# A change to a kernel

A Trainium2 kernel in raw Bass. Each change is traced through the code before it is run; then its result is given, and at the end why.

## The inputs

From the reference program:

~~~python
D_MODEL = 1024
BATCH = 1
SEQ = 2048
DEPTH = 1
GRID_W = 64
CTX_LEN = 256
N_HEADS = 8
N_KV_HEADS = 2
HEAD_DIM = 64
WINDOW = 128
BLOCK = 128
ROPE_BASE = 10000.0
M_HEADS = 4
M_DIM = 128
CHUNK = 128
CONV_W = 3
ATT_WIDTH = N_HEADS * HEAD_DIM
KV_WIDTH = N_KV_HEADS * HEAD_DIM
M_WIDTH = M_HEADS * M_DIM
MIX_WIDTH = ATT_WIDTH + M_WIDTH
IN_SPLITS = (ATT_WIDTH, KV_WIDTH, KV_WIDTH, M_WIDTH, M_WIDTH, M_WIDTH, M_WIDTH, 4 * M_HEADS)
IN_COLS = sum(IN_SPLITS)
N_EXPERTS = 16
EXPERT_FF = 512
CAPACITY = 2
EPS = 1e-6
NEG = -1e30
f32 = jnp.float32
D_MIX = D_MODEL
ATTN_HEADS = 4
QK_NOPE_DIM = 128
QK_ROPE_DIM = 64
QK_HEAD_DIM = QK_NOPE_DIM + QK_ROPE_DIM
V_HEAD_DIM = 128
ATTN_WIDTH = ATTN_HEADS * V_HEAD_DIM
Q_LORA_RANK = 256
KV_LORA_RANK = 128
ROPE_THETA = 10000.0
Q_BLOCK = 128
LRU_WIDTH = D_MIX - ATTN_WIDTH
LRU_HEADS = 4
LRU_BLOCK = LRU_WIDTH // LRU_HEADS
CONV_WIDTH = 4
LRU_C = 8.0
IN_PROJ_WIDTH = Q_LORA_RANK + KV_LORA_RANK + QK_ROPE_DIM + 2 * LRU_WIDTH
def setup_inputs(seed=0):
    out = dict(first_inputs(seed))
    for name, value in second_inputs(seed + 1).items():
        if name != "x":
            out[name + "_2"] = value
    return out
def setup_inputs(seed=0):
    import zlib
    import numpy as np
    out = dict(_drawn_inputs(seed))
    spreads = {}
    factors = {'norm1_w': 5.118,
     'norm2_w': 6.051,
     'q_norm_w': 8.0,
     'k_norm_w': 8.0,
     'sink': 8.0,
     'mlstm_norm_w': 5.51,
     'norm1_g_2': 3.895,
     'q_a_norm_2': 8.0,
     'kv_a_norm_2': 11.626,
     'q_norm_2': 8.0,
     'k_norm_2': 8.0,
     'lru_ba_2': 64.0,
     'lru_bx_2': 48.728,
     'attn_out_norm_2': 31.2,
     'lru_out_norm_2': 28.024,
     'b_router_group_2': 38.792,
     'b_router_expert_2': 45.272,
     'conv_b_2': 8.0,
     'norm2_g_2': 8.0}
    for name, (base, spread) in spreads.items():
        noise = np.random.default_rng([zlib.crc32(name.encode()), seed]).standard_normal(out[name].shape)
        drawn = base * np.exp(spread * noise) if base else spread * noise
        out[name] = __import__('jax').numpy.asarray(drawn.astype(out[name].dtype))
    for name, factor in factors.items():
        out[name] = (out[name] * factor).astype(out[name].dtype)
    return out
~~~

## The kernel

This version passes the check below. Parts that the changes do not touch are left out, as marked.

~~~python
from contextlib import ExitStack
import concourse.bass as bass
import numpy as np
from concourse import mybir
F32 = mybir.dt.float32
BF16 = mybir.dt.bfloat16
I32 = mybir.dt.int32
U32 = mybir.dt.uint32
ALU = mybir.AluOpType
ACT = mybir.ActivationFunctionType
AX = mybir.AxisListType.X
P = 128
D = 1024
KD = D // P
SEQ = 2048
CTX = 256
ROWS = CTX + SEQ
# ... lines 18 to 20 left out
HEADS, KV_HEADS, HEAD = 8, 2, 64
ATT_W, KV_W = HEADS * HEAD, KV_HEADS * HEAD
M_HEADS, M_DIM = 4, 128
M_W = M_HEADS * M_DIM
FM_COLS = 1024
TM1 = [(0, 512), (512, 256), (1792, 512), (2304, 272), (2576, 256)]
TM1_W = sum(n for _, n in TM1)
# ... lines 28 to 36 left out
class Chain:
    def __init__(self, engine, sem, turn=0, per=0, first=0):
        self.engine, self.sem, self.base, self.n = engine, sem, turn * per + first, 0
    def done(self, ins):
        ins.then_inc(self.sem, 1)
        self.n += 1
        self.engine.wait_ge(self.sem, self.base + self.n)
class Stage:
    def __init__(self, nc, name):
        self.nc, self.name, self.stack, self.sems = nc, name, ExitStack(), []
# ... lines 47 to 53 left out
    def sb(self, name, shape, dt=F32):
        return self.stack.enter_context(self.nc.sbuf_tensor(f"{self.name}_{name}", shape, dt))
    def ps(self, name, shape, dt=F32):
        return self.stack.enter_context(self.nc.psum_tensor(f"{self.name}_{name}", shape, dt))
# ... lines 58 to 62 left out
def constants(nc, K):
    K["ident"] = nc.alloc_sbuf_tensor("ident", [P, P], F32)
    K["ones"] = nc.alloc_sbuf_tensor("ones", [P, P], F32)
    K["tri_le"] = nc.alloc_sbuf_tensor("tri_le", [P, P], F32)
    K["tri_ge"] = nc.alloc_sbuf_tensor("tri_ge", [P, P], F32)
    K["eps"] = nc.alloc_sbuf_tensor("eps", [P, 1], F32)
# ... lines 69 to 83 left out
class Modulation:
# ... lines 85 to 96 left out
        self.s, self.K, self.NV, self.vectors, self.rows_out = s, K, NV, vectors, rows_out
# ... lines 98 to 106 left out
        self.small_in, self.silued = s.sem("mod_small_in"), s.sem("mod_silued")
        self.landed = [s.sem(f"mod_landed{j}") for j in range(self.BUFS)]
        self.made, self.added, self.turned = s.sem("mod_made"), s.sem("mod_added"), s.sem("mod_turned")
# ... lines 110 to 123 left out
    def load(self, sp, n):
        if n >= self.BUFS:
            sp.wait_ge(self.made, n // self.ACROSS - 1)
        j = n % self.BUFS
        sp.dma_start(self.w[:, j, :, :], self.w_view[:, :, n * BANK:(n + 1) * BANK]).then_inc(self.landed[j], 16)
# ... lines 129 to 145 left out
    def add(self, dve, g):
        dve.wait_ge(self.made, g + 1)
        dve.tensor_tensor(self.row[:, g, :], self.banks[g % len(self.banks)], self.b[:, g, :], ALU.add
                          ).then_inc(self.added, 1)
# ... lines 150 to 170 left out
    def put(self, sp):
        sp.wait_ge(self.added, self.TURNS)
        out = self.rows_out.rearrange("(a g j c) -> a j g c", a=1, j=self.ACROSS, c=BANK)
        for j in range(self.ACROSS):
# ... lines 175 to 197 stand in the diff
def first_modulation(nc, K, results, c, vectors, w_mod, b_mod, norm1, first_weights):
    A, Q = Modulation.ACROSS, Modulation.QUAD
    NV = len(vectors)
    cols, scale1 = results[0], results[1]
    with Stage(nc, "mod1") as s:
# ... lines 203 to 207 left out
        psT = s.ps("psT", [P, BANK])
        landed = [s.sem(f"landed{k}") for k in range(0, KD, 2)]
        names = ("cleared", "small_in", "silued", "made", "added", "turned", "copied", "scaled")
        cleared, small_in, silued, made, added, turned, copied, scaled = (s.sem(n) for n in names)
# ... lines 212 to 266 left out
        self.A, self.Q = Modulation.ACROSS, Modulation.QUAD
# ... lines 268 to 282 left out
    def load(self, sp, g, r, passed):
        if r or not isinstance(g, int) or g > 1:
            sp.wait_ge(self.made, g * 2 - 2 + r)
            sp.sem_inc(passed, 1)
        sp.dma_start(self.w[:, :], self.w_mod[bass.ds(g * P - P, P), (1 + r) * self.A * BANK:(2 + r) * self.A * BANK]
                     ).then_inc(self.landed, 16)
    def choose_c(self, pool, g, par):
        if not isinstance(g, int) or g > 2:
            pool.wait_ge(self.made, g * 2 - 4)
        pool.tensor_copy(self.cb[:, par, :], self.c[:, bass.ds(g - 1, 1), :].rearrange("p k v -> p (k v)")).then_inc(self.c_ready, 1)
    def product(self, pe, g, r, par, bank):
        pe.wait_ge(self.c_ready, g)
        pe.wait_ge(self.landed, g * 32 - 16 + 16 * r)
        for j in range(self.A):
            mm = pe.matmul(bank[j * self.Q:(j + 1) * self.Q, :], self.cb[:, par, :], self.w[:, j * BANK:(j + 1) * BANK],
                           start=True, stop=True, tile_position=(0, j * self.Q))
        mm.then_inc(self.made, 1)
    def add(self, dve, g, r, bank):
        if isinstance(g, int) and g == 1:
            dve.wait_ge(self.small_in, self.SMALL)
        else:
            dve.wait_ge(self.added, g * 2 - 3 + r)
        dve.wait_ge(self.made, g * 2 - 1 + r)
        dve.tensor_tensor(self.row[:, r, :], self.row[:, r, :], bank, ALU.add).then_inc(self.added, 1)
# ... lines 307 to 328 left out
def first_projection(nc, K, groups, first_weights, late_mod, rope, q_norm, k_norm, taps, tm_out, qT_out, kT_out, conv_out, tm_k,
                     gate_rows):
    TB, G, D2 = 2, 256, M_DIM
    w, x, x_landed = first_weights.w, first_weights.x, first_weights.x_landed
    n_cols, fm_lo, tm_chunks = w.shape[2], 768, TM1
    H, W, KEEP = HEADS + KV_HEADS, ATT_W + KV_W, ATT_W + 128
    NF, NC = FM_COLS // P, len(tm_chunks)
    NT = TB * NC
    U, NB = NF + NT, 3
    MOD_AFTER = (NF + 4, NF + 8)
    L = G + 2
    total = sum(g[1] for g in groups)
    Q_UNITS = M_W // P
# ... lines 342 to 349 stand in the diff
        sq = s.sb("sq", [P, D])
        st = s.sb("st", [P, TB, 3])
        hT = s.sb("hT", [P, 2, KD, G])
        fm = s.sb("fm", [P, 2, NF, L])
        tm = s.sb("tm", [P, TB, TM1_W])
        wt = s.sb("wt", [P, W])
        cs = s.sb("cs", [P, 2, TB, 64])
        qsq = s.sb("qsq", [P, TB, W])
        qst = s.sb("qst", [P, TB, 3, H])
        t = s.sb("t", [P, 4, W // 2])
        o = s.sb("o", [P, TB, W])
        oT = s.sb("oT", [P, TB, 4, P])
        okT = s.sb("okT", [P, TB, P])
        tap = s.sb("tap", [P, 3, NF])
        y = s.sb("y", [P, NF, G])
        kt = s.sb("kt", [P, TB, 4, P])
        psT = s.ps("psT", [P, 4, BANK])
        psU = s.ps("psU", [P, NB, BANK])
        psX = s.ps("psX", [P, BANK])
        mod = LateModulation(nc, s, *late_mod)
        fixed = s.sem("fixed")
        FIXED = 16 * (H + 1)
        cs_landed = [s.sem(f"cs_landed{j}") for j in range(2)]
        tm_stored = [s.sem(f"tm_stored{j}") for j in range(TB)]
# ... lines 374 to 380 left out
        qv = qT_out.rearrange("(g p) t -> p g t", p=P)
        cv = conv_out.rearrange("(f p) t -> p f t", p=P)
        kv = tm_k.rearrange("(t p) c -> p t c", p=P)
        def late(g, by=1):
            return not isinstance(g, int) or g >= by
        def turns(engine, body):
            at = 0
            for m, (xs, n, A, B) in enumerate(groups):
                after = None
# ... lines 390 to 403 stand in the diff
            def load(g, par, i, xs, A, B):
                for j in range(TB):
                    if late(g):
                        sp.wait_ge(turned, g * TB * 2 - TB * 2 + 2 * (j + 1))
                    sp.dma_start(x[:, j, :], xs[bass.ds(i * G + j * P, P), :]).then_inc(x_landed[j], 16)
# ... lines 409 to 425 stand in the diff
            sp.dma_start(tap[:, :, :], taps).then_inc(fixed, 16)
            mod.load_small(sp)
            turns(sp, body)
            mod.put(sp)
        @block.vector
        def _(dve):
# ... lines 432 to 442 left out
            def rotate(b, par):
# ... lines 444 to 450 left out
                for j in range(TB):
# ... lines 452 to 457 left out
                    cos = cs[:, par, j, 0:32].unsqueeze(1).to_broadcast([P, H, 32])
                    sin = cs[:, par, j, 32:64].unsqueeze(1).to_broadcast([P, H, 32])
                    tv = [t[:, q, :].rearrange("p (h d) -> p h d", d=32) for q in range(4)]
# ... lines 461 to 468 left out
                    if late(b) and j == 0:
                        dve.wait_ge(q_turned, b * 3)
                    for half, (x0, x1, op) in enumerate(((tv[0], tv[1], ALU.subtract), (tv[2], tv[3], ALU.add))):
                        c = slice(32 * half, 32 * half + 32)
                        dve.tensor_tensor(oq[:, :, :, c],
                                          x0[:, 0:HEADS, :].rearrange("p (kv g) d -> p kv g d", kv=KV_HEADS),
                                          x1[:, 0:HEADS, :].rearrange("p (kv g) d -> p kv g d", kv=KV_HEADS), op
# ... lines 476 to 493 stand in the diff
                for q in (1, 2):
                    ins = dve.scalar_tensor_tensor(out=y[:, f, :], in0=fm[:, par, f, q:q + G], scalar=tap[:, q, f:f + 1],
                                                   in1=y[:, f, :], op0=ALU.mult, op1=ALU.add)
                    if q == 1:
                        ch.done(ins)
                ins.then_inc(conved, 1)
            def body(g, par, following):
                if following:
                    norm(*following)
# ... lines 503 to 509 stand in the diff
                    for c, lo, n, at, by in chunks_of(g):
# ... lines 511 to 523 stand in the diff
            dve.tensor_scalar(wt[:, 0:ATT_W], wt[:, 0:ATT_W], -HEAD ** -0.5, None, ALU.mult).then_inc(w_ready, 1)
            dve.wait_ge(w_ready, 1)
# ... lines 526 to 535 stand in the diff
        def _(act):
            def root(g, par, i, xs, A, B):
                for j in range(TB):
                    act.wait_ge(dch, g * 2 * TB + j + 1)
                    act.activation(st[:, j, 1:2], st[:, j, 0:1], ACT.Sqrt, bias=K["eps"][:, 0:1]).then_inc(rooted, 1)
# ... lines 541 to 549 left out
            def q_root(b):
                for j in range(TB):
                    act.wait_ge(summed, b * TB + (j + 1))
                    act.activation(qst[:, j, 1, :], qst[:, j, 0, :], ACT.Sqrt, scale=1.0 / HEAD, bias=K["eps"][:, 0:1]
                                   ).then_inc(q_rooted, 1)
            def q_keep(b):
                if late(b):
                    act.wait_ge(q_stored, b * 48)
                for j in range(TB):
                    act.wait_ge(q_turned, b * 3 + (j + 1))
# ... lines 560 to 570 stand in the diff
                act.wait_ge(k_turned, b * TB + (j + 1))
                act.activation(kt[:, j, :, :], psX[:, :].rearrange("p (h d) -> p h d", h=4), ACT.Copy).then_inc(k_kept, 1)
            def body(g, par, following):
                if following and late(g):
# ... lines 575 to 591 stand in the diff
                    q_keep(g - 1)
                    gate_conv(g - 1)
            root(*first)
# ... lines 595 to 614 stand in the diff
                        if late(g):
                            pe.wait_ge(hT_ready, g * TB * 2 - TB * 2 + 2 * j + h + 1)
                        for k in range(4 * h, 4 * h + 4):
# ... lines 618 to 620 left out
            def turn_q(b, part):
                pe.wait_ge(rotated, b * (4 * TB) + (4 * TB if part == 2 else 4 * (part + 1)))
# ... lines 623 to 633 left out
            def turn_k(b, j, q_done):
                pe.wait_ge(silued, b + 1)
                if j:
                    pe.wait_ge(k_kept, b * TB + j)
                else:
                    pe.wait_ge(q_kept, q_done * 3)
                    if not isinstance(b, int) or b > 0:
                        pe.wait_ge(k_kept, b * TB)
                for h in range(4):
                    mm = pe.transpose(psX[:, h * P:(h + 1) * P], y[:, 4 + h, j * P:(j + 1) * P], K["ident"][:, :])
# ... lines 644 to 650 stand in the diff
                    for c, lo, n, at, by in chunks_of(g):
                        columns[NF + j * NC + c] = (j, lo, n)
# ... lines 653 to 666 stand in the diff
                    if same_bank:
                        if same_bank[-1] < NF:
                            pe.wait_ge(fm_kept, g * NF + same_bank[-1] + 1)
                        else:
                            pe.wait_ge(tm_kept, g * NT + same_bank[-1] - NF + 1)
                    elif late(g):
                        pe.wait_ge(tm_kept, g * NT)
                    for k in range(KD):
                        if u < NF:
                            mm = pe.matmul(psU[:, u % NB, 0:G], w[:, k, fm_lo + u * P:fm_lo + (u + 1) * P],
                                           hT[:, par, k, :], start=(k == 0), stop=(k == KD - 1))
                        else:
                            j, lo, n = columns[u]
# ... lines 680 to 707 stand in the diff
            pool.memset(fm[:, :, :, :], 0.0).then_inc(zeroed, 1)
# ... lines 709 to 733 stand in the diff
                if late(g):
                    put_q(g - 1)
                put_tm(g, 1)
                if late(g):
                    put_y(g - 1)
# ... lines 739 to 752 stand in the diff
        self.k_rows, self.v_rows = tm_k, tm1[:, 768:768 + M_W]
        self.kk = stack.enter_context(nc.sbuf_tensor("ml_kk", [P, self.n, M_HEADS, M_DIM], F32))
        self.v = stack.enter_context(nc.sbuf_tensor("ml_v", [P, self.n, M_HEADS, M_DIM + 1], F32))
        self.landed = nc.alloc_semaphore("ml_kv_landed")
        self.ALL = self.n * 32
    def load(self, sp, c):
        for tile, rows in ((self.kk, self.k_rows), (self.v, self.v_rows)):
            sp.dma_start(tile[:, bass.ds(c, 1), :, 0:M_DIM].rearrange("p c h d -> p (c h) d"),
                         rows[bass.ds(c * P, P), :].rearrange("p (h d) -> p h d", h=M_HEADS)).then_inc(self.landed, 16)
def window_attention(nc, K, tm1, qT, kT, sink, att_out, chunk_rows):
# ... lines 763 to 766 left out
    G = HEADS // KV_HEADS
    LO = BANK - SPAN
# ... lines 769 to 771 left out
        ident = s.sb("ident", [P, P], BF16)
# ... lines 773 to 791 left out
        landed = [s.sem(f"landed{j}") for j in range(2)]
# ... lines 793 to 799 left out
        qv = qT.rearrange("(g p) t -> p g t", p=P)
        vv = tm1.rearrange("(t p) c -> p t c", p=P)
        ov = att_out.rearrange("(g p) t -> p g t", p=P)
        def late(n, by):
            return not isinstance(n, int) or n >= by
# ... lines 805 to 843 left out
            pool.tensor_copy(ident[:, :], K["ident"][:, :]).then_inc(fill, 1)
# ... lines 845 to 911 left out
            def body(n, j):
                for g in range(G):
                    pe.wait_ge(exped, n * 2 * G + 2 * g + 2)
                    following(n, j, g, scores)
                    turn(n, j, g)
                    if late(n, 1):
                        for c in ((0,), (1,), (2,), (3, 4))[g]:
                            mix(n - 1, 1 - j, c)
# ... lines 920 to 1013 left out
    NC, H = ROWS // P, M_HEADS
    W = NC * H
# ... lines 1016 to 1121 left out
                dve.tensor_scalar(dg[:, d, :], K["ident"][0:W, 0:W], pm[:, d, P - 1:P], None, ALU.mult).then_inc(scanned, 1)
# ... lines 1123 to 1149 left out
    NC = ROWS // P
    SKIP = CTX // P
    H = M_HEADS
# ... lines 1153 to 1159 left out
        ident = s.sb("ident", [P, P], BF16)
# ... lines 1161 to 1166 left out
        wk = s.sb("wk", [P, 2, H, P])
# ... lines 1168 to 1380 left out
    NT = SEQ // P
# ... lines 1382 to 1385 left out
        wr = s.sb("wr", [P, KD, n_logits])
# ... lines 1387 to 1401 left out
        psX = s.ps("psX", [P, BANK])
        psL = s.ps("psL", [P, BANK])
        nw_landed, w_landed = s.sem("nw_landed"), s.sem("w_landed")
        passed = s.sem("passed")
        mix_landed = [s.sem(f"mix_landed{j}") for j in range(2)]
        direct_landed = [s.sem(f"direct_landed{j}") for j in range(2)]
        x_landed = [s.sem(f"x_landed{j}") for j in range(2)]
# ... lines 1409 to 1505 left out
            def body(n, j):
                if there(n):
                    rest(n, j)
                if there(n + 2):
                    norm(n + 2, j)
# ... lines 1511 to 1581 left out
            def body(n, j):
                if there(n + 1):
                    product(n + 1, 1 - j)
                if there(n + 2):
                    turn(n + 2, j)
                if there(n - 1):
                    route(n - 1)
                if there(n):
                    turn_xn(n, j)
# ... lines 1591 to 1593 left out
            def body(n, j):
                if there(n):
                    r = bass.ds(n * P, P)
                    pool.wait_ge(xn_ready, n + 1)
                    pool.dma_start(x_out[r, :], xo[:, j, :]).then_inc(x_stored[j], 16)
                    pool.dma_start(xn_out[r, :], xn[:, j, :]).then_inc(x_stored[j], 16)
                if there(n - 1):
                    pool.wait_ge(lg_ready, n)
                    pool.dma_start(logits_out[bass.ds(n * P - P, P), :], lg[:, 1 - j, :]).then_inc(l_stored[1 - j], 16)
# ... lines 1603 to 1624 left out
        data = s.sb("data", [P, T, 5, E], BF16)
# ... lines 1626 to 1642 left out
        mod = Modulation(nc, s, mod_results, K, *mod_arrays, [psI[:, 0, 0, :], psM[:, :]],
                         [psI[:, 0, 1, :], psI[:, 1, 0, :], psI[:, 1, 1, :]])
# ... lines 1645 to 1809 left out
        at = s.sb("at", [P, 2, J], I32)
# ... lines 1811 to 1814 left out
        psT = s.ps("psT", [P, 2, BANK])
# ... lines 1816 to 1999 left out
    TB, G, TURNS = 2, 256, SEQ // 256
    H, LB, TAPS = A_HEADS, L_W // P, 4
    n_cols = w_in.shape[1]
    NF = FM_COLS // P
    NP = NF // 2
    U = NP + TB
    L = G + TAPS - 1
    T, F = SEQ // P, ROPE // 2
# ... lines 2008 to 2024 left out
        fm = s.sb("fm", [P, 2, NF, L])
        tm = s.sb("tm", [P, TB, TM2_W])
# ... lines 2027 to 2035 left out
        cs = s.sb("cs", [P, TB, ROPE])
# ... lines 2037 to 2052 left out
        oT = s.sb("oT", [P, TB, 12, P])
# ... lines 2054 to 2058 left out
        sp_ = s.sb("sp", [P, 6, LB])
        wg = s.sb("wg", [P, 2, LB, P])
        xc, r, ig, a, gel, lo = (s.sb(n, [P, LB, G]) for n in ("xc", "r", "ig", "a", "gel", "lo"))
        carried = s.sb("carried", [P, 2, LB])
        nrm = s.sb("nrm", [P, G])
        psT = s.ps("psT", [P, 2, BANK])
        psU = s.ps("psU", [P, 2, BANK])
        psX = s.ps("psX", [P, XB, BANK])
# ... lines 2067 to 2076 left out
        x_landed = [s.sem(f"x_landed{j}") for j in range(TB)]
# ... lines 2078 to 2084 left out
        def late(g, by=1):
            return not isinstance(g, int) or g >= by
# ... lines 2087 to 2093 left out
        last = TURNS - 1
        @block.sync
        def _(sp):
            def load(g):
                for j in range(TB):
                    if late(g):
                        sp.wait_ge(turned, g * (2 * TB) - 2 * TB + 2 * (j + 1))
                    sp.dma_start(x[:, j, :], x_in[bass.ds(g * G + j * P, P), :]).then_inc(x_landed[j], 16)
# ... lines 2102 to 2106 left out
            def body(g, par, follows):
                load_pos(g, par)
                if follows:
                    load(g + 1)
# ... lines 2111 to 2195 left out
            def edges(g, par):
                dve.wait_ge(fm_kept, g * NP + NP)
                if late(g):
                    dve.wait_ge(convolved, g * LB)
                dve.tensor_copy(fm[:, 1 - par, 0:LB, 0:TAPS - 1], fm[:, par, 0:LB, G:L]).then_inc(edged, 1)
# ... lines 2201 to 2613 left out
            def body(g, par, follows):
                if late(g, 2):
                    put_lru(g - 2)
                if late(g):
                    for j in range(TB):
                        put_v(g - 1, j)
                    for j in range(TB):
                        put_turned(g - 1, j)
# ... lines 2622 to 2633 left out
    NT = SEQ // P
    H = A_HEADS
    tile_of = [NT - 1 - n // 2 if n % 2 == 0 else n // 2 for n in range(NT)]
    groups = [-(-(t + 1) // 4) for t in tile_of]
# ... lines 2638 to 2659 left out
        landed = [s.sem(f"landed{j}") for j in range(2)]
# ... lines 2661 to 2673 left out
        before = [sum(groups[n % 2:n:2]) for n in range(NT)]
# ... lines 2675 to 2823 left out
    T, E, G = SEQ // P, EXPERTS2, GROUPS2
# ... lines 2825 to 2827 left out
        bias = s.sb("bias", [P, G + E])
# ... lines 2829 to 2847 left out
        place = s.sb("place", [P, 2, 2, T], I32)
# ... lines 2849 to 2860 left out
        (landed, dch, made, exp_in, exped, marked, counted, spread, tabled) = (s.sem(n) for n in names)
# ... lines 2862 to 2988 left out
    def __init__(self, nc, stack, w_up, w_down):
        self.w_up, self.w_down = w_up, w_down
        self.wu = stack.enter_context(nc.sbuf_tensor("moe2_wu", [P, SLOTS2, KD, 2 * FF2], F32))
        self.wd = stack.enter_context(nc.sbuf_tensor("moe2_wd", [P, SLOTS2, FF2 // P, D], F32))
        self.first = [nc.alloc_semaphore(f"moe2_first{j}") for j in range(SLOTS2)]
    def load(self, sp, e, j, landed):
        sp.dma_start(self.wu[:, j, :, :].rearrange("p k n -> p (k n)"), self.w_up[bass.ds(e, 1), :, :].rearrange("e p n -> p (e n)")
                     ).then_inc(landed, 16)
        sp.dma_start(self.wd[:, j, :, :].rearrange("p k n -> p (k n)"), self.w_down[bass.ds(e, 1), :, :].rearrange("e p n -> p (e n)")
                     ).then_inc(landed, 16)
# ... lines 2999 to 3010 left out
        at = s.sb("at", [P, XB, 1], I32)
# ... lines 3012 to 3015 left out
        psT = s.ps("psT", [P, 2, BANK])
        psD = s.ps("psD", [P, 2, BANK])
        psH = s.ps("psH", [P, BANK])
        landed = [s.sem(f"landed{j}") for j in range(WB)]
# ... lines 3020 to 3026 left out
        def late(u, by):
            return not isinstance(u, int) or u >= by
# ... lines 3029 to 3071 left out
            def body(u, j):
                if late(u, 1) and (not isinstance(u, int) or u + XB - 1 < NU):
                    gather(u + (XB - 1), (j - 1) % XB)
                if late(u, 1):
                    put(u - 1, (j - 1) % 2)
# ... lines 3077 to 3205 left out
def hybrid_blocks(nc, A, out):
    K = {}
    def scratch(name, shape, dt=F32):
        return nc.dram_tensor(name, list(shape), dt).ap()
    def columns(tile, lo, v):
        return [tile[:, lo + k, v:v + 1] for k in range(KD)]
    constants(nc, K)
    mod1, mod2 = scratch("mod1_out", [6 * D]), scratch("mod2_out", [6 * D])
    cols1, s11, s12 = mod1_results = Modulation.results(nc, "mod1", 2)
    gate_rows = nc.alloc_sbuf_tensor("gate_rows", [P, ROWS // P, 16], F32)
    def mod_row(m, n):
        return m.rearrange("(a n) -> a n", a=1)[:, n * D:(n + 1) * D]
    tm1 = scratch("tm1", [ROWS, TM1_W])
    qT, kT = scratch("qT", [4 * P, ROWS]), scratch("kT", [P, ROWS])
# ... lines 3220 to 3229 stand in the diff
    h_dirs = [scratch("h_f", [ROWS, M_W]), scratch("h_b", [ROWS, M_W])]
    gate_cols = nc.alloc_sbuf_tensor("gate_cols", [P, 5, 2, ROWS // P, M_HEADS], F32)
    neg_rows = scratch("neg_rows", [2, ROWS // P * M_HEADS, P])
# ... lines 3233 to 3286 left out
def kernel(**inputs):
# ... lines 3288 to 3317 left out
    feeds, A = {}, {}
    for n, a in arrays.items():
        a = np.ascontiguousarray(a)
        feeds[f"in_{n}"] = a
        A[n] = nc.dram_tensor(f"in_{n}", list(a.shape), mybir.dt.from_np(a.dtype), kind="ExternalInput").ap()
# ... lines 3323 to 3326 left out
~~~

## The check

Each version is built for the chip and then run in the instruction-level simulator with its race detector on. The run must end, and the outputs must be finite and agree with the reference within bounds. A version can fail by a data race, a semaphore race, a deadlock, NaN or inf, wrong values, a read of memory that it has not written, or a refusal by the build. The simulator fills memory that was never written with NaN and refuses most reads of bytes that still belong to an earlier tile. The race detector takes semaphore waits and drains, with what follows from them, as order. Queue order serves between TensorE's matmuls and transposes, except in the row-tile case below; on another engine it does not order a compute instruction's write after an earlier compute instruction's read, whatever the distance. It also counts as data races, when nothing orders them, two engines on one PSUM bank and 32-partition quadrant, reads included; two matmuls from different row tiles of one tiling mode into one bank and quadrant; and two Pool instructions in which different Q7 cores both read or both write the same 16 partitions, the cores being counted from each operand's start partition. A wait on an engine's compute instruction covers its earlier compute instructions. Most reads of SBUF or PSUM bytes last written under another tensor's name are refused, padding included.

## Change 1, to the kernel above

~~~diff
--- before.py
+++ after.py
@@ -175,23 +175,19 @@
             sp.dma_start(out[:, j, :, :], self.row[j * self.QUAD:j * self.QUAD + 1, :, :]).then_inc(self.stored, 16)
         sp.wait_ge(self.stored, 16 * self.ACROSS)
 class FirstWeights:
-    def __init__(self, nc, stack, w_in, ctx):
+    def __init__(self, nc, stack, w_in, x_rows):
         self.w = stack.enter_context(nc.sbuf_tensor("inp1_w", [P, KD, w_in.shape[1]], F32))
         self.x = stack.enter_context(nc.sbuf_tensor("inp1_x", [P, 2, D], F32))
-        self.view, self.ctx = w_in.rearrange("(k p) n -> p k n", p=P), ctx
+        self.view, self.x_rows = w_in.rearrange("(k p) n -> p k n", p=P), x_rows
         self.x_landed = [nc.alloc_semaphore(f"inp1_x_landed{j}") for j in range(2)]
-        self.key_landed, self.ctx_landed, self.rest_landed = (nc.alloc_semaphore(f"inp1_{n}_landed") for n in ("wk", "wc", "wr"))
+        self.fm_landed, self.tm_landed = nc.alloc_semaphore("inp1_fm_landed"), nc.alloc_semaphore("inp1_tm_landed")
     def load(self, sp):
         for j in range(2):
-            sp.dma_start(self.x[:, j, :], self.ctx[j * P:(j + 1) * P, :]).then_inc(self.x_landed[j], 16)
-        q_lo, k_lo, v_lo, o_lo = 768, 768 + M_W, 768 + FM_COLS, 768 + FM_COLS + M_W
-        assert ATT_W == M_W
-        for landed, lo, hi in ((self.key_landed, k_lo, v_lo), (self.ctx_landed, ATT_W, q_lo), (self.ctx_landed, v_lo, o_lo),
-                               (self.ctx_landed, o_lo, self.w.shape[2])):
-            self.load_columns(sp, landed, lo, hi)
+            sp.dma_start(self.x[:, j, :], self.x_rows[j * P:(j + 1) * P, :]).then_inc(self.x_landed[j], 16)
+        self.load_columns(sp, self.fm_landed, 768, 768 + FM_COLS)
+        self.load_columns(sp, self.tm_landed, 0, 768)
     def load_rest(self, sp):
-        for lo in (768, 0):
-            self.load_columns(sp, self.rest_landed, lo, lo + M_W)
+        self.load_columns(sp, self.tm_landed, 768 + FM_COLS, self.w.shape[2])
     def load_columns(self, sp, landed, lo, hi):
         for k in range(0, KD, 4):
             sp.dma_start(self.w[:, k:k + 4, lo:hi], self.view[:, k:k + 4, lo:hi]).then_inc(landed, 16)
@@ -342,8 +338,14 @@
     CTX_CHUNKS = {1: tm_chunks[1], 2: tm_chunks[2], 4: (n_cols - 16, 16)}
     tm_at = [sum(n for _, n in tm_chunks[:c]) for c in range(NC)]
     tm_at_ctx = {1: tm_at[1], 2: tm_at[2], 4: TM1_W - 16}
+    def is_ctx(g):
+        return isinstance(g, int) and g == total - 1
+    def place(g):
+        return 0 if is_ctx(g) else g * G + CTX
+    def tile_of(g):
+        return 0 if is_ctx(g) else g * TB + CTX // P
     def chunks_of(g):
-        if isinstance(g, int) and g == 0:
+        if is_ctx(g):
             return [(c, *CTX_CHUNKS[c], tm_at_ctx[c], by) for c, by in ((1, 2), (2, 1), (4, 2))]
         return [(c, *tm_chunks[c], tm_at[c], 1) for c in range(NC)]
     with Stage(nc, "inp1") as s:
@@ -390,14 +392,16 @@
                 if m + 1 < len(groups):
                     after = (at + n, (at + n) % 2, 0, *groups[m + 1][:1], *groups[m + 1][2:])
                 if n > 1:
-                    body(at, at % 2, (at + 1, (at + 1) % 2, 1, xs, A, B))
-                    with engine.Fori(0, (n - 2) // 2) as q:
+                    for i in range(2):
+                        body(i, i, (i + 1, 1 - i, i + 1, xs, A, B))
+                    with engine.Fori(1, n // 2 - 1) as q:
                         for r in range(2):
-                            i = q * 2 + (1 + r)
-                            body(i + at, (at + 1 + r) % 2, (i + (at + 1), (at + r) % 2, i + 1, xs, A, B))
+                            i = q * 2 + r
+                            body(i, r, (i + 1, 1 - r, i + 1, xs, A, B))
+                    body(n - 2, 0, (n - 1, 1, n - 1, xs, A, B))
                 body(at + n - 1, (at + n - 1) % 2, after)
                 at += n
-            assert all(g[1] == 1 or g[1] % 2 == 0 for g in groups)
+            assert [n % 2 for _, n, _, _ in groups] == [0, 1]
         first = (0, 0, 0, groups[0][0], *groups[0][2:])
         @block.sync
         def _(sp):
@@ -409,17 +413,17 @@
             def load_rope(g, par):
                 if late(g, 2):
                     sp.wait_ge(rotated, g * (4 * TB) - 4 * TB)
-                sp.dma_start(cs[:, par, :, :], rope[bass.ds(g * G, G), :].rearrange("(j p) d -> p j d", p=P)
+                sp.dma_start(cs[:, par, :, :], rope[bass.ds(place(g), G), :].rearrange("(j p) d -> p j d", p=P)
                              ).then_inc(cs_landed[par], 16)
             def body(g, par, following):
                 load_rope(g, par)
                 if following:
                     load(*following)
-                if late(g):
+                if not late(g):
+                    first_weights.load_rest(sp)
+                if not is_ctx(g):
                     for r in range(2):
-                        mod.load(sp, g, r, passed)
-                else:
-                    first_weights.load_rest(sp)
+                        mod.load(sp, g + 1, r, passed)
             for h in range(H):
                 sp.dma_start(wt[:, h * HEAD:(h + 1) * HEAD],
                              (q_norm if h < HEADS else k_norm).to_broadcast([P, HEAD])).then_inc(fixed, 16)
@@ -476,18 +480,49 @@
                                           ).then_inc(rotated, 1)
                         dve.tensor_tensor(ov[:, HEADS:H, c], x0[:, HEADS:H, :], x1[:, HEADS:H, :], op
                                           ).then_inc(rotated, 1)
+            def rotate_keys(b, par):
+                c = slice(ATT_W, W)
+                dve.wait_ge(tm_kept, b * NT + NT)
+                for j in range(TB):
+                    dve.tensor_tensor(qsq[:, j, c], tm[:, j, c], tm[:, j, c], ALU.mult).then_inc(squared, 1)
+                dve.wait_ge(squared, b * TB + TB)
+                for j in range(TB):
+                    dve.tensor_reduce(qst[:, j, 0, HEADS:H], qsq[:, j, c].rearrange("p (h d) -> p h d", d=HEAD), AX, ALU.add
+                                      ).then_inc(summed, 1)
+                dve.wait_ge(cs_landed[par], b * 8 + (16 - 8 * par))
+                dve.wait_ge(q_turned, b * 3)
+                ch = Chain(dve, qch, b, 4 * TB)
+                dve.wait_ge(q_rooted, b * TB + TB)
+                ch.done(dve.reciprocal(qst[:, :, 2, HEADS:H], qst[:, :, 1, HEADS:H]))
+                kv = tm[:, :, c].rearrange("p j (h d) -> p j h d", d=HEAD)
+                ch.done(dve.tensor_tensor(kv, kv, qst[:, :, 2, HEADS:H].unsqueeze(3).to_broadcast([P, TB, KV_HEADS, HEAD]), ALU.mult))
+                ch.done(dve.tensor_tensor(tm[:, :, c], tm[:, :, c], wt[:, c].unsqueeze(1).to_broadcast([P, TB, KV_W]), ALU.mult))
+                F = HEAD // 2
+                lo, hi = kv[:, :, :, 0:F], kv[:, :, :, F:HEAD]
+                cos, sin = (cs[:, par, :, q * F:(q + 1) * F].unsqueeze(2).to_broadcast([P, TB, KV_HEADS, F]) for q in range(2))
+                tv = [t[:, q, 0:TB * KV_HEADS * F].rearrange("p (j h d) -> p j h d", j=TB, h=KV_HEADS) for q in range(4)]
+                dve.tensor_tensor(tv[0], lo, cos, ALU.mult)
+                dve.tensor_tensor(tv[1], hi, sin, ALU.mult)
+                dve.tensor_tensor(tv[2], hi, cos, ALU.mult)
+                ch.done(dve.tensor_tensor(tv[3], lo, sin, ALU.mult))
+                ov = o[:, :, c].rearrange("p j (h d) -> p j h d", d=HEAD)
+                dve.tensor_tensor(ov[:, :, :, 0:F], tv[0], tv[1], ALU.subtract).then_inc(rotated, 1)
+                dve.tensor_tensor(ov[:, :, :, F:HEAD], tv[2], tv[3], ALU.add).then_inc(rotated, 1)
             def edges(b, par, ends):
-                if ends:
-                    if late(b, 2):
-                        dve.memset(fm[:, par, :, L - 1:L], 0.0).then_inc(edged, 1)
-                        dve.wait_ge(edged, b * 2 - 1)
+                if is_ctx(b):
+                    dve.memset(fm[:, par, Q_UNITS:NF, L - 1:L], 0.0).then_inc(edged, 1)
+                    dve.wait_ge(edged, b * 2 + 1)
+                elif ends:
+                    dve.memset(fm[:, par, :, L - 1:L], 0.0).then_inc(edged, 1)
+                    dve.memset(fm[:, 1 - par, Q_UNITS:NF, 0:1], 0.0).then_inc(edged, 1)
+                    dve.wait_ge(edged, b * 2 + 2)
                 else:
                     dve.tensor_copy(fm[:, par, :, L - 1:L], fm[:, 1 - par, :, 1:2]).then_inc(edged, 1)
                     dve.tensor_copy(fm[:, 1 - par, :, 0:1], fm[:, par, :, L - 2:L - 1]).then_inc(edged, 1)
-                    dve.wait_ge(edged, b * 2)
+                    dve.wait_ge(edged, b * 2 + 2)
             def convolve(b, par, f):
-                ch = Chain(dve, cch, b, 2 * NF, 2 * f)
-                if f == 0 and late(b):
+                ch = Chain(dve, cch, b, 2 * NF, 2 * f - (2 * Q_UNITS if is_ctx(b) else 0))
+                if f == (Q_UNITS if is_ctx(b) else 0) and late(b):
                     dve.wait_ge(y_stored, b * 16)
                     dve.wait_ge(k_turned, b * TB)
                 ch.done(dve.tensor_scalar(y[:, f, :], fm[:, par, f, 0:G], tap[:, 0, f:f + 1], None, ALU.mult))
@@ -503,7 +538,7 @@
                 if late(g):
                     rotate(g - 1, 1 - par)
                     dve.wait_ge(fm_kept, g * NF + NF)
-                    edges(g - 1, 1 - par, isinstance(g, int) and g == 1)
+                    edges(g - 1, 1 - par, is_ctx(g))
                 for j in range(TB):
                     if late(g):
                         dve.wait_ge(tm_stored[j], g * 16)
@@ -511,13 +546,17 @@
                         u = NF + j * NC + c
                         dve.wait_ge(unit, g * U + u + 1)
                         dve.tensor_copy(tm[:, j, at:at + n], psU[:, u % NB, 0:n]).then_inc(tm_kept, by)
-                        if late(g) and j * NC + c < NF:
+                        if is_ctx(g):
+                            at_f = NF * (j * NC + c - by + 1) // NT
+                            for f in range(at_f, NF * (j * NC + c + 1) // NT):
+                                convolve(g - 1, 1 - par, f)
+                        elif late(g) and j * NC + c < NF:
                             convolve(g - 1, 1 - par, j * NC + c)
-                        if late(g) and u in MOD_AFTER:
-                            mod.add(dve, g, MOD_AFTER.index(u), psT[:, MOD_AFTER.index(u), :])
+                        if not is_ctx(g) and u in MOD_AFTER:
+                            mod.add(dve, g + 1, MOD_AFTER.index(u), psT[:, MOD_AFTER.index(u), :])
                     dve.wait_ge(tm_kept, g * NT + (j + 1) * NC)
-                    dve.tensor_copy(gate_rows[:, bass.ds(g * TB + j, 1), 0:8], tm[:, j, TM1_W - 16:TM1_W - 8].unsqueeze(1)).then_inc(gated, 1)
-                    backward = 1 - j if not late(g) else g * (-TB) + (ROWS // P + 1 - j)
+                    dve.tensor_copy(gate_rows[:, bass.ds(tile_of(g) + j, 1), 0:8], tm[:, j, TM1_W - 16:TM1_W - 8].unsqueeze(1)).then_inc(gated, 1)
+                    backward = CTX // P - 1 - j if is_ctx(g) else g * (-TB) + (ROWS // P - 1 - j)
                     dve.tensor_copy(gate_rows[:, bass.ds(backward, 1), 8:16], tm[:, j, TM1_W - 8:TM1_W].unsqueeze(1)).then_inc(gated, 1)
             norm(*first)
             dve.wait_ge(fixed, FIXED)
@@ -526,10 +565,10 @@
             dve.wait_ge(zeroed, 2)
             turns(dve, body)
             last = total - 1
+            rotate_keys(last, last % 2)
             edges(last, last % 2, True)
-            for f in range(NF):
+            for f in range(Q_UNITS, NF):
                 convolve(last, last % 2, f)
-            rotate(last, last % 2)
             mod.finish(dve)
             dve.wait_ge(gated, 2 * TB * total)
         @block.scalar
@@ -560,11 +599,23 @@
                     act.activation(oT[:, j, :, :], psX[:, :].rearrange("p (g t) -> p g t", g=4), ACT.Copy).then_inc(q_kept, 1)
                 act.wait_ge(q_turned, b * 3 + 3)
                 act.activation(okT[:, :, :], psX[:, 0:TB * P].rearrange("p (j t) -> p j t", j=TB), ACT.Copy).then_inc(q_kept, 1)
+            def gate_ctx(b):
+                act.wait_ge(conved, b * NF + NF - Q_UNITS)
+                act.activation(y[:, Q_UNITS:NF, :], y[:, Q_UNITS:NF, :], ACT.Silu).then_inc(silued, 1)
+            def q_root_ctx(b):
+                act.wait_ge(summed, b * TB + TB)
+                act.activation(qst[:, :, 1, HEADS:H], qst[:, :, 0, HEADS:H], ACT.Sqrt, scale=1.0 / HEAD, bias=K["eps"][:, 0:1]
+                               ).then_inc(q_rooted, TB)
+            def k_keep_ctx(b):
+                act.wait_ge(q_turned, b * 3 + 1)
+                act.activation(okT[:, :, :], psX[:, 0:TB * P].rearrange("p (j t) -> p j t", j=TB), ACT.Copy).then_inc(q_kept, 1)
             def gate_conv(b):
                 act.wait_ge(conved, b * NF + NF)
                 act.activation(y[:, :, :], y[:, :, :], ACT.Silu).then_inc(silued, 1)
                 act.wait_ge(silued, b + 1)
                 act.activation(y[:, 0:4, :], y[:, 0:4, :], ACT.Copy, scale=D2 ** -0.5).then_inc(scaled, 1)
+            def K_AT(g):
+                return (Q_UNITS + 2, Q_UNITS + 3) if is_ctx(g) else (3, 5)
             def k_keep(b, j):
                 if late(b) and j == 0:
                     act.wait_ge(k_stored, b * 16)
@@ -575,17 +626,17 @@
                     root(*following)
                 if late(g, 2):
                     act.wait_ge(conved, g * NF - NF)
-                made_from = 0 if late(g) else Q_UNITS
+                made_from = Q_UNITS if is_ctx(g) else 0
                 for u in range(made_from, NF):
                     act.wait_ge(unit, g * U + u + 1)
                     act.activation(fm[:, par, u, 1:1 + G], psU[:, u % NB, 0:G], ACT.Copy
                                    ).then_inc(fm_kept, 1 if u > made_from else 1 + made_from)
-                    if u == NF - 2 and not late(g):
+                    if u == 1 and not late(g):
                         root(*following)
-                    if u == 1 and late(g):
+                    if u == made_from + 1 and late(g):
                         q_root(g - 1)
-                    if u in (3, 5) and late(g, 2):
-                        k_keep(g - 2, u // 2 - 1)
+                    if u in K_AT(g) and late(g, 2):
+                        k_keep(g - 2, K_AT(g).index(u))
                 if following:
                     evacuate(*following)
                 if late(g):
@@ -595,20 +646,21 @@
             evacuate(*first)
             act.wait_ge(zeroed, 2)
             turns(act, body)
+            last = total - 1
+            q_root_ctx(last)
             mod.keep(act, [psT[:, 2 + r, :] for r in range(2)])
-            last = total - 1
             for j in range(TB):
                 k_keep(last - 1, j)
-            gate_conv(last)
+            act.wait_ge(q_stored, 48 * last)
+            k_keep_ctx(last)
+            gate_ctx(last)
             for j in range(TB):
                 k_keep(last, j)
-            q_root(last)
-            q_keep(last)
         @block.tensor
         def _(pe):
             def turn(g, par, i, xs, A, B):
-                if late(g, 3):
-                    pe.wait_ge(mod.added, g * 2 - 4)
+                if late(g, 2):
+                    pe.wait_ge(mod.added, g * 2 - 2)
                 for j in range(TB):
                     pe.wait_ge(x_scaled, g * TB + j + 1)
                     for h in range(2):
@@ -644,7 +696,9 @@
                 mm.then_inc(k_turned, 1)
             def body(g, par, following):
                 pe.wait_ge(hT_ready, g * TB * 2 + TB * 2)
-                made_from = 0 if late(g) else Q_UNITS
+                made_from = Q_UNITS if is_ctx(g) else 0
+                K_AT = (Q_UNITS + 1, Q_UNITS + 2) if is_ctx(g) else (2, 4)
+                Q_AT = (NF + 1, NF + 2, NF + 4) if is_ctx(g) else (NF + 1, NF + 3, NF + 5)
                 stands_for = {made_from: 1 + made_from}
                 columns = {}
                 for j in range(TB):
@@ -653,14 +707,12 @@
                         stands_for[NF + j * NC + c] = by
                 made = [u for u in range(made_from, U) if u < NF or u in columns]
                 if not late(g):
-                    pe.wait_ge(first_weights.key_landed, 16 * 2)
-                elif isinstance(g, int) and g == 1:
-                    pe.wait_ge(first_weights.rest_landed, 16 * 4)
+                    pe.wait_ge(first_weights.fm_landed, 16 * 2)
                 for u in range(made_from, U):
                     if u == NF and following:
                         turn(*following)
                     if u == NF and not late(g):
-                        pe.wait_ge(first_weights.ctx_landed, 16 * 6)
+                        pe.wait_ge(first_weights.tm_landed, 16 * 4)
                     if u not in made:
                         continue
                     same_bank = [v for v in made if v < u and v % NB == u % NB]
@@ -680,28 +732,28 @@
                             mm = pe.matmul(psU[:, u % NB, 0:n], hT[:, par, k, j * P:(j + 1) * P], w[:, k, lo:lo + n],
                                            start=(k == 0), stop=(k == KD - 1))
                     mm.then_inc(unit, stands_for.get(u, 1))
-                    if u + 1 in MOD_AFTER and late(g):
+                    if u + 1 in MOD_AFTER and not is_ctx(g):
                         r = MOD_AFTER.index(u + 1)
-                        if following:
-                            pe.wait_ge(hT_ready, g * TB * 2 + TB * 4)
-                        mod.product(pe, g, r, par, psT[:, r, :])
-                    if u in (2, 4) and late(g, 2):
-                        turn_k(g - 2, u // 2 - 1, g - 1)
-                    if u in (NF + 1, NF + 3, NF + 5) and late(g):
-                        turn_q(g - 1, (u - NF) // 2)
+                        pe.wait_ge(hT_ready, g * TB * 2 + TB * 4)
+                        mod.product(pe, g + 1, r, par, psT[:, r, :])
+                    if u in K_AT and late(g, 2):
+                        turn_k(g - 2, K_AT.index(u), g - 1)
+                    if u in Q_AT and late(g):
+                        turn_q(g - 1, Q_AT.index(u))
             turn(*first)
             turns(pe, body)
             mod.turn(pe, K, [psT[:, 2 + r, :] for r in range(2)])
             last = total - 1
             for j in range(TB):
                 turn_k(last - 1, j, last)
+            pe.wait_ge(rotated, last * (4 * TB) + 2)
+            pe.wait_ge(k_kept, TB * last)
+            for j in range(TB):
+                mm = pe.transpose(psX[:, j * P:(j + 1) * P], o[:, j, ATT_W:W], K["ident"][:, :])
+            mm.then_inc(q_turned, 1)
+            pe.wait_ge(q_kept, last * 3 + 1)
             for j in range(TB):
                 turn_k(last, j, last)
-            for part in range(3):
-                turn_q_last = part
-                if part == 0:
-                    pe.wait_ge(k_kept, TB * total)
-                turn_q(last, turn_q_last)
         @block.gpsimd
         def _(pool):
             pool.memset(tm[:, :, :], 0.0).then_inc(zeroed, 1)
@@ -709,25 +761,26 @@
             def put_k(b):
                 pool.wait_ge(k_kept, b * TB + TB)
                 pool.sem_inc(passed, 1)
-                pool.dma_start(kv[:, bass.ds(b * TB, TB), :], kt[:, :, :, :].rearrange("p j h d -> p j (h d)")).then_inc(k_stored, 16)
+                pool.dma_start(kv[:, bass.ds(tile_of(b), TB), :], kt[:, :, :, :].rearrange("p j h d -> p j (h d)")).then_inc(k_stored, 16)
             def put_q(b):
                 for j in range(TB):
                     pool.wait_ge(q_kept, b * 3 + (j + 1))
                     pool.sem_inc(passed, 1)
-                    pool.dma_start(qv[:, :, bass.ds(b * G + j * P, P)], oT[:, j, :, :]).then_inc(q_stored, 16)
+                    pool.dma_start(qv[:, :, bass.ds(place(b) + j * P, P)], oT[:, j, :, :]).then_inc(q_stored, 16)
                 pool.wait_ge(q_kept, b * 3 + 3)
                 pool.sem_inc(passed, 1)
-                pool.dma_start(kT_out[:, bass.ds(b * G, G)], okT[:, :, :].rearrange("p j t -> p (j t)")).then_inc(q_stored, 16)
+                pool.dma_start(kT_out[:, bass.ds(place(b), G)], okT[:, :, :].rearrange("p j t -> p (j t)")).then_inc(q_stored, 16)
             def put_y(b):
                 pool.wait_ge(scaled, b + 1)
                 pool.sem_inc(passed, 1)
-                pool.dma_start(cv[:, :, bass.ds(b * G, G)], y[:, :, :]).then_inc(y_stored, 16)
+                pool.dma_start(cv[:, :, bass.ds(place(b), G)], y[:, :, :]).then_inc(y_stored, 16)
             def put_tm(g, j):
                 pool.wait_ge(tm_kept, g * NT + (j + 1) * NC)
-                pool.dma_start(tm_out[bass.ds(g * G + j * P, P), W:TM1_W], tm[:, j, W:TM1_W]).then_inc(tm_stored[j], 16)
+                hi = tm_at[3] if is_ctx(g) else TM1_W
+                pool.dma_start(tm_out[bass.ds(place(g) + j * P, P), W:hi], tm[:, j, W:hi]).then_inc(tm_stored[j], 16)
             def body(g, par, following):
-                if late(g):
-                    mod.choose_c(pool, g, par)
+                if not is_ctx(g):
+                    mod.choose_c(pool, g + 1, par)
                 if late(g, 2):
                     put_k(g - 2)
                 put_tm(g, 0)
@@ -739,14 +792,14 @@
             turns(pool, body)
             last = total - 1
             put_k(last - 1)
-            put_y(last)
+            pool.wait_ge(q_kept, last * 3 + 1)
+            pool.dma_start(kT_out[:, 0:CTX], okT[:, :, :].rearrange("p j t -> p (j t)")).then_inc(q_stored, 16)
             put_k(last)
-            put_q(last)
             for j in range(TB):
                 pool.wait_ge(tm_stored[j], 16 * total)
-            pool.wait_ge(q_stored, 48 * total)
+            pool.wait_ge(q_stored, 48 * last + 16)
             pool.wait_ge(k_stored, 16 * total)
-            pool.wait_ge(y_stored, 16 * total)
+            pool.wait_ge(y_stored, 16 * last)
 class ChunkRows:
     def __init__(self, nc, stack, tm_k, tm1):
         self.n = ROWS // P
@@ -3220,10 +3273,10 @@
     conv, tm_k = scratch("conv", [FM_COLS, ROWS]), scratch("tm_k", [ROWS, M_W])
     with ExitStack() as stack:
         mod1_c = stack.enter_context(nc.sbuf_tensor("mod1_c", [P, KD, Modulation.QUAD], F32))
-        first_weights = FirstWeights(nc, stack, A["w_in"], A["ctx"])
+        first_weights = FirstWeights(nc, stack, A["w_in"], A["x"])
         first_modulation(nc, K, mod1_results, mod1_c, [A["c"], A["c_ctx"]], A["w_mod"], A["b_mod"], A["norm1_w"], first_weights)
-        first_projection(nc, K, [(A["ctx"], 1, columns(s11, 0, 1), columns(cols1, 0, 1)),
-                                 (A["x"], SEQ // 256, columns(s11, 0, 0), columns(cols1, 0, 0))],
+        first_projection(nc, K, [(A["x"], SEQ // 256, columns(s11, 0, 0), columns(cols1, 0, 0)),
+                                 (A["ctx"], 1, columns(s11, 0, 1), columns(cols1, 0, 1))],
                          first_weights, (mod1_results, mod1_c, A["w_mod"], A["b_mod"], A["norm2_w"], mod1),
                          A["rope1"], A["q_norm_w"], A["k_norm_w"], A["conv_qk"], tm1, qT, kT, conv, tm_k, gate_rows)
     attT = scratch("attT", [ATT_W, SEQ])
~~~

### Trace

1. Inventory, in diff order.
 - `FirstWeights`: first rows come from x; semaphores `fm_landed`, `tm_landed`.
 - Helpers `is_ctx`, `place`, `tile_of`: the ctx group becomes the last one, g=8.
 - `turns`: two unrolled trips, `Fori(1, n // 2 - 1)`, then trips 6, 7 and 8.
 - SP: rope offset; `mod.load(g + 1)` from group 0.
 - DVE: new `rotate_keys`; changed `edges`, `convolve`, `gate_rows` indices and tail.
 - ACT: `gate_ctx`, `q_root_ctx`, `k_keep_ctx`, `K_AT`, tail.
 - PE: `made_from`, `K_AT`, `Q_AT`, products of `g + 1`, tail.
 - Pool: store addresses, narrower ctx `tm` store, tail. The caller swaps the groups.

2. Turns. With n=8 the calls are body(0,0), body(1,1), q=1,2 giving 2,3,4,5, then 6, 7 and body(8,0,None). Parity is g%2 throughout. The last x body gets `after` = (8, 0, 0, ctx). Loop trips all have g≥2, so `late(g, 2)` being true for a register value is right.

3. Weights. `fm_landed` gets two DMAs, and PE waits for 32. `tm_landed` gets two in `load` and two in `load_rest`, and PE waits for 64 before u=8. Only the full count is awaited, which fits the Trainium skill on DMA increments: intermediate values say nothing. Columns 0:768, 768:1792 and 1792:end cover everything. SP issues `load_rest` before `mod.load(1, 1)`, whose wait needs a product at u=11, so that wait does not block the weights.

4. Late modulation. Bodies 0..7 pass 1..8, as eight products did before. `choose_c(g+1)` waits `made` 2g-2, which covers body g-2, the last user of the same `cb` parity. `add(1, r)` takes the `small_in` branch; `add(2, 0)` waits `added` 1. PE `turn(g)` now waits `added` 2g-2: at g=2 this is 2, body 0's adds; at g=8 it is 14, through body 6. The product waits `hT_ready` 4g+8, so psT banks 0 and 1 are evacuated. Can body 0 stall there? ACT roots group 1 at u==1, DVE scales, PE turns at u=8, and ACT evacuates after the fm units; none needs the product.

5. PE body 8 banks. Made units are 4..7, 9, 10, 12, 14, 15, 17. Increments 5,1,1,1,2,1,2,2,1,2 give 5,6,7,8,10,11,13,15,16,18, meeting every `g * U + u + 1`. Units 4, 5 and 6 wait `tm_kept` 80; 7 waits `fm_kept` 69, which ACT's first increment of 5 supplies. Unit 14 (bank 2) follows 5 and waits `fm_kept` 70; 12 waits `tm_kept` 82, supplied by the increment of 2; 15 waits 85; 17 waits 87. All reachable, and each bank is drained first.

6. Is there a cycle through psX in body 8? PE turns k of group 6 after u=5 and u=6; ACT keeps them at u=6 and u=7. The second turn needs `k_kept` 13, given after ACT keeps unit 6, already issued. The q turns come after u=9, 10, 12 and need `rotated` from DVE's `rotate(7)`, which needs only `q_root(7)` at ACT u==5. No cycle. The rest of `turn_q` is left out.

7. Convolve in body 8. Chunks (1,2), (2,1), (4,2) give ranges [0,1), [1,2), [2,4), then [4,5), [5,6), [6,8): every f once. Chain base for ctx is 128+2f-8, so f=4 starts at 128, the count after eight groups.

8. Edges. Trips b=0..6 give two increments each, 14; `edges(7)` adds two and waits 16; `edges(8)` adds one and waits 17. The left ctx column, `fm[:, 1 - par, Q_UNITS:NF, 0:1]` with par=1, is buffer 0, which ctx uses. Does clearing the right ctx column race the last tap read of group 6? ACT waited `conved` 56 before refilling buffer 0, and DVE waited `fm_kept` 72. That orders it. Group 0's left zero comes from Pool's memset of `fm`.

9. `rotate_keys(8)`. Columns 512:640 of `tm` come from chunk 1 and `tm_kept` 90 is awaited. `qsq` and `qst` reuse: `rotate(7)` already waited on ACT's roots, downstream of its sums. `t` and `o` reuse: `q_turned` 24 comes from PE after `rotated` 64, covering both DVE's reads of `t` and PE's reads of `o`. `cs_landed[0]` is awaited at 80, five loads. In-place writes to `tm` follow the `squared` wait; each chain step waits. The three unchained products are covered by the fourth's wait. The Pool store reads `tm` from column 640, disjoint. Views have three free dimensions and legal bounds (128 of 320 columns in `t`).

10. Tail order. ACT: `q_root_ctx` needs `summed` 18, issued by DVE before it waits `q_rooted` 18. `mod.keep`, then `k_keep(7)`, then `q_stored` 384 from `put_q(7)`, so `okT` is free. PE waits `rotated` 66 and `k_kept` 16, transposes into psX, raises `q_turned` to 25; ACT raises `q_kept` to 25; PE then turns ctx k after `silued` 9. DVE's conv of ctx waits `y_stored` 128 and `k_turned` 16, both met before. `conved` reaches 68, as `gate_ctx` asks. `k_keep(8)` waits `k_stored` 128, from `put_k(7)`. Pool's ctx key store is issued only after `q_kept` 25, so it cannot help fill 384. Final counts 400, 144 and 128 match the stores.

11. Gate rows. Forward tile is 2g+2+j for x and j for ctx. Backward is 17-j-2g for x, equal to the old formula shifted by one group; ctx is 1-j. All 18 tiles are written, and `gated` ends at 36.

12. What is no longer stored: ctx rows of `qT`, `conv` and `tm1[:, 1280:]`. Does a later stage read them? `ChunkRows` reads `tm1[:, 768:768 + M_W]` and `tm_k`, both still written for ctx, as are values 640:768 and kT. Formerly ctx queries were never projected, and later code has `SKIP = CTX // P`. The reading lines are left out; nothing printed shows a read.

13. Weighing. No printed line fails. The riskiest new access is the `t`, `o` and psX reuse in the ctx key path, closed by `dve.wait_ge(q_turned, b * 3)` and `pe.wait_ge(k_kept, TB * last)`. The remaining risk is an unseen reader of the dropped ctx rows. The forecast is that the check passes.

Verdict before the run: it passes the check (chance of passing: 80 in 100).

### Result

The version passed the check.

## Why change 1 passed

A near version read memory that it had not written, or went out of bounds:

~~~text
RuntimeError: Attempt to read data for sbuf tensor inp1_kt (id: 37) accessed memory that's uninitialized
~~~

From that version to this one:

~~~diff
--- before.py
+++ after.py
@@ -393,12 +393,14 @@
                     after = (at + n, (at + n) % 2, 0, *groups[m + 1][:1], *groups[m + 1][2:])
                 if n > 1:
-                    body(at, at % 2, (at + 1, (at + 1) % 2, 1, xs, A, B))
-                    with engine.Fori(0, (n - 2) // 2) as q:
+                    for i in range(2):
+                        body(i, i, (i + 1, 1 - i, i + 1, xs, A, B))
+                    with engine.Fori(1, n // 2 - 1) as q:
                         for r in range(2):
-                            i = q * 2 + (1 + r)
-                            body(i + at, (at + 1 + r) % 2, (i + (at + 1), (at + r) % 2, i + 1, xs, A, B))
+                            i = q * 2 + r
+                            body(i, r, (i + 1, 1 - r, i + 1, xs, A, B))
+                    body(n - 2, 0, (n - 1, 1, n - 1, xs, A, B))
                 body(at + n - 1, (at + n - 1) % 2, after)
                 at += n
-            assert all(g[1] == 1 or g[1] % 2 == 0 for g in groups)
+            assert [n % 2 for _, n, _, _ in groups] == [0, 1]
         first = (0, 0, 0, groups[0][0], *groups[0][2:])
         @block.sync
~~~

The easiest place to break is the first x trips. `late` returns true for any register value of g. With x first, `at` is 0, so trip 1 has no group g-2 although a loop register would claim one.

`for i in range(2):` makes trips 0 and 1 with Python integers, so `late(1, 2)` is false. `engine.Fori(1, n // 2 - 1)` then runs q = 1 and 2, that is g = 2 to 5; 6, 7 and 8 are integers again.

The near version kept `Fori(0, (n - 2) // 2)` with `i = q * 2 + (1 + r)`, so its loop began at g = 1. Pool's `if late(g, 2):` then called `put_k(g - 2)` with b = -1. Its wait, `pool.wait_ge(k_kept, b * TB + TB)`, asked for 0 and passed, and the store read `kt` before ACT's `k_keep` had written it. The message names `inp1_kt`; that `put_k` is the reader is likely, being the only printed reader of `kt`. The rule comes from the message and the check: a version can fail by a read of memory that it has not written, as this store's read of `kt` did.

In the kernel before the change ctx was group 0 and `at` was 1 for x. `body(at, ...)` took g = 1 as an integer and the loop started at 2, so the same `late` test was safe.

On a chip. No chip run of this version is shown, and a pass in the simulator leaves that open.

The trace in hindsight. The forecast was right. Step 2 decided it: it listed integer trips 0 and 1, loop trips 2 to 5, and concluded that `late(g, 2)` "being true for a register value is right". It did not follow this to `put_k` or `kt`, and step 13 named the ctx key path as the riskiest access instead.

Recounted, no step's conclusion is false, but two phrases are loose. Step 4's "eight products" are sixteen, two for each of eight groups, as its own waits count them. Step 6's "needs only `q_root(7)`" leaves out `rotate`'s wait for `q_turned` 21, which PE's body 7 already meets. Steps 6 and 9 lean partly on left-out lines of `turn_q` and `rotate`, and step 10 on those of `mod.keep`. Step 12 left open whether a later stage reads the dropped ctx rows; the pass settles that for the simulator, since no such read was refused and the outputs agreed.

To carry over. To be checked when groups of an unrolled-plus-looped pipeline are reordered: the first register trip against every guard such as `late(g, 2)` that is true for any register. Where the guarded code uses data that is not yet written on that trip, as `put_k(g - 2)` does with `kt`, starting the loop no earlier than that guard's bound cures it.
